# A change to a kernel

A Trainium2 kernel in raw Bass. Each change is traced through the code before it is run; then its result is given, and at the end why.

## The inputs

From the reference program:

~~~python
D_MODEL = 1024
BATCH = 1
SEQ = 512
DEPTH = 1
CHUNK = 64
Q_BLOCK = 64
ROPE_THETA = 500000.0
EPS = 1e-6
A_HEADS = 8
A_HEAD_DIM = 64
A_WIDTH = A_HEADS * A_HEAD_DIM
IDX_HEADS = 16
IDX_DIM = 64
TOPK_MAX = 256
B_HEADS = 4
B_HEAD_DIM = 128
B_WIDTH = B_HEADS * B_HEAD_DIM
CONV_WIDTH = 4
IN_SIZES = (
    A_WIDTH, A_WIDTH, A_WIDTH, A_WIDTH,
    IDX_HEADS * IDX_DIM, IDX_DIM, IDX_HEADS,
    B_WIDTH, B_WIDTH, B_WIDTH, B_WIDTH, B_WIDTH,
    B_HEADS, B_HEADS,
    D_MODEL, D_MODEL,
)
N_IN = sum(IN_SIZES)
kernel_name = 'hybrid_dsa_mlstm_gated_merge'
_drawn_inputs = setup_inputs
def setup_inputs(seed: int = 0) -> dict:
    key = jax.random.key(seed)
    ks = jax.random.split(key, 12)
    f32 = jnp.float32
    x = jax.random.normal(ks[0], (BATCH, SEQ, D_MODEL), f32)
    norm_g = 1.0 + 0.05 * jax.random.normal(ks[1], (DEPTH, D_MODEL), f32)
    w_in = jax.random.normal(ks[2], (DEPTH, D_MODEL, N_IN), f32) * D_MODEL ** -0.5
    conv_w = jax.random.normal(ks[3], (DEPTH, CONV_WIDTH, 2 * B_WIDTH), f32) * CONV_WIDTH ** -0.5
    conv_b = 0.02 * jax.random.normal(ks[4], (DEPTH, 2 * B_WIDTH), f32)
    b_igate = 0.1 * jax.random.normal(ks[5], (DEPTH, B_HEADS), f32)
    b_fgate = 3.0 + 3.0 * jax.random.uniform(ks[6], (DEPTH, B_HEADS), f32)
    head_norm_g = 1.0 + 0.05 * jax.random.normal(ks[7], (DEPTH, B_WIDTH), f32)
    w_branch_a = jax.random.normal(ks[8], (DEPTH, A_WIDTH, D_MODEL), f32) * A_WIDTH ** -0.5
    w_branch_b = jax.random.normal(ks[9], (DEPTH, B_WIDTH, D_MODEL), f32) * B_WIDTH ** -0.5
    w_out = jax.random.normal(ks[10], (DEPTH, D_MODEL, D_MODEL), f32) * D_MODEL ** -0.5
    final_norm_g = 1.0 + 0.05 * jax.random.normal(ks[11], (D_MODEL,), f32)
    return {'x': x, 'norm_g': norm_g, 'w_in': w_in, 'conv_w': conv_w, 'conv_b': conv_b,
            'b_igate': b_igate, 'b_fgate': b_fgate, 'head_norm_g': head_norm_g,
            'w_branch_a': w_branch_a, 'w_branch_b': w_branch_b, 'w_out': w_out,
            'final_norm_g': final_norm_g}
def setup_inputs(seed=0):
    import zlib
    import numpy as np
    out = dict(_drawn_inputs(seed))
    spreads = {}
    factors = {'conv_b': 8.0, 'b_igate': 8.0, 'head_norm_g': 3.752}
    for name, (base, spread) in spreads.items():
        noise = np.random.default_rng([zlib.crc32(name.encode()), seed]).standard_normal(out[name].shape)
        drawn = base * np.exp(spread * noise) if base else spread * noise
        out[name] = __import__('jax').numpy.asarray(drawn.astype(out[name].dtype))
    for name, factor in factors.items():
        out[name] = (out[name] * factor).astype(out[name].dtype)
    return out
~~~

## The kernel

This version passes the check below. Parts that the changes do not touch are left out, as marked.

~~~python
from contextlib import ExitStack
import concourse.bass as bass
from concourse import mybir
ALU = mybir.AluOpType
ACT = mybir.ActivationFunctionType
F32 = mybir.dt.float32
F32R = mybir.dt.float32r
P = 128
D_MODEL = 1024
SEQ = 512
CHUNK = 64
EPS = 1e-6
A_HEADS, A_DIM = 8, 64
IDX_HEADS, IDX_DIM = 16, 64
B_HEADS, B_DIM = 4, 128
CONV_WIDTH = 4
TOPK = min(256, SEQ // 4)
ROPE_THETA = 500000.0
ROT = A_DIM // 4
HALF = ROT // 2
WIDTH = 512
TILES = SEQ // P
KT = D_MODEL // P
KW = WIDTH // P
SIZES = (("aq", 512), ("ak", 512), ("av", 512), ("az", 512), ("iq", 1024), ("ik", 64), ("iw", 16),
         ("bq", 512), ("bk", 512), ("bv", 512), ("bz", 512), ("bo", 512), ("bi", 4), ("bf", 4),
         ("ga", 1024), ("gb", 1024))
COL = {}
N_IN = 0
for _name, _size in SIZES:
    COL[_name] = N_IN
    N_IN += _size
SMALL_A = IDX_DIM + IDX_HEADS
SMALL = SMALL_A + 2 * B_HEADS
GROUPS = ("iq0", "iq1", "aq", "ak", "bq", "bk", "bv", "av", "bo", "bz", "az")
GROUP_COL = {"iq0": COL["iq"], "iq1": COL["iq"] + WIDTH, **{n: COL[n] for n in GROUPS[2:]}}
CHAN_GROUPS = ("bq", "bk")
UNITS = [("small", 0)] + [(g, j) for g in GROUPS for j in ((3, 2, 1) if g in ("iq0", "iq1") else range(TILES))]
UNIT = {u: n for n, u in enumerate(UNITS)}
N_IQ = 6
STAGED = [u for u in UNITS if u[0] in ("iq0", "iq1", "aq", "ak")]
SLOT = 1024
N_SMALL_SLOTS = 1
GATE0 = N_SMALL_SLOTS + 4 * len(GROUPS)
OUT0 = GATE0 + 3 * KT
N_SLOTS = OUT0 + KT
DVE_SLOTS = (0, OUT0 + 2, OUT0 + 4, OUT0 + 6, OUT0 + 7)
RAW = 3
SPLIT = 8
RELUS = 4
def group_slot(g):
    return N_SMALL_SLOTS + 4 * GROUPS.index(g)
SCORES = [(i, h) for i in (3, 2, 1) for h in range(IDX_HEADS)]
ATTN = [(i, h) for i in range(TILES) for h in range(A_HEADS)]
def first_quarter(g):
    return 4 * [u[0] for u in UNITS].index(g)
def score_place(s):
    return first_quarter("iq1") + 4 + (4 * s) // 5
def plan():
    at = {}
    def put(p, *job):
        at.setdefault(p, []).append(job)
    first = {g: first_quarter(g) for g in GROUPS}
    put(first["iq0"], "small_tok")
    put(first["iq0"] + 3, "ik_chan")
    put(first["iq0"] + 8, "gate_rows", 1)
    put(first["iq0"] + 8, "gate_rows", 0)
    put(first["iq1"] + 3, "gate_cols")
    for n, u in enumerate(STAGED):
        put(4 * UNIT[u] + 4 + 2, "stage_chan", n)
    for s in range(len(SCORES)):
        put(score_place(s), "score", s)
    for h in range(B_HEADS):
# ... lines 74 to 79 left out
        for i in range(TILES):
            put(p + 4 + i, "pv_b", h, i)
    for p in range(len(ATTN) + 4):
        q = first["bo"] + p
        if p >= 4:
            put(q, "pv_a", p - 4)
        if 2 <= p < len(ATTN) + 2:
            put(q, "probs_chan", p - 2)
        if p < len(ATTN):
            put(q, "qk_a", p)
    for j in range(TILES):
# ... lines 91 to 94 left out
SIDE, FIRST = plan()
OUT_UNITS = [(i, s, slice(s * WIDTH, (s + 1) * WIDTH)) for i in range(TILES) for s in range(2)][:-1] + \
    [(TILES - 1, 1, slice(WIDTH, WIDTH + WIDTH // 2)), (TILES - 1, 2, slice(WIDTH + WIDTH // 2, 2 * WIDTH))]
LAST_SIDE = ("out_a_chan", TILES - 1)
RING_OF = {"small_tok": "tr", "ik_chan": "tr", "gate_rows": "tr", "gate_cols": "tr", "stage_chan": "tr",
           "decay_rows": "tr", "probs_chan": "tr", "out_a_chan": "tr", "out_b_chan": "tr",
           "score": "q", "qk_b": "q", "qk_a": "q", "pv_b": "o", "pv_a": "o"}
def fills():
    n = {"tr": 0, "q": 0, "o": 0}
    last = {}
    bank, before, order = {}, {}, {}
    for job in [job for p in sorted(SIDE) for job in SIDE[p]] + [LAST_SIDE]:
        order[job] = len(order)
        ring = RING_OF[job[0]]
        if job[0] == "pv_a" and ATTN[job[1]][1]:
            bank[job] = bank[("pv_a", job[1] - 1)]
            before[job] = None
# ... lines 112 to 117 left out
BANK, BEFORE, ORDER = fills()
OUT_ORDER = sorted([("out_a_chan", j) for j in range(TILES)] + [("out_b_chan", j) for j in range(TILES)],
                   key=ORDER.get)
ROUNDS = TOPK // 8
def round_plan():
    at = {}
    start = score_place(IDX_HEADS - 1) + 1
    for r in range(ROUNDS):
        at.setdefault(start + 2 * r, []).append((3, r))
    pairs = start + 2 * ROUNDS
    assert pairs > score_place(len(SCORES) - 1)
    for r in range(ROUNDS):
        at.setdefault(pairs + 3 * r, []).append((2, r))
        at.setdefault(pairs + 3 * r, []).append((1, r))
    return at
TOPK_AT = round_plan()
NO_KEY = -3.0e38
TAKEN = -3.3e38
BETWEEN = -3.15e38
MASKED = -1.0e30
def hybrid_kernel(nc, x, norm_g, w_in, conv_w, conv_b, b_igate, b_fgate, head_norm_g,
                  w_branch_a, w_branch_b, w_out, final_norm_g, ident_d, rope_d, out):
    ctx = ExitStack()
    with ctx:
        def sem(name):
            return ctx.enter_context(nc.semaphore(name))
        top = [(nc.sbuf_base + 31) // 32 * 32]
        def zone(size):
            at = top[0]
            top[0] += size
            return at
        def at(name, shape, dt, offset):
            return nc.alloc_sbuf_tensor_at(name, shape, dt, offset=offset)
        z_hhi, z_hlo = zone(16384), zone(16384)
        z_raw = zone(RAW * 4096)
        z_whi, z_wlo = zone(SPLIT * 4096), zone(SPLIT * 4096)
        z_const = zone(4096)
        z_negm = zone(2048)
        z_a = zone(18432)
        z_b = zone(6144)
        z_c = zone(16384)
        z_d = zone(8192)
        z_h = zone(12288)
        z_f = zone(16384)
        z_g1 = zone(8256)
        z_g2 = zone(8256)
        h_hi = at("h_hi", [P, KT, SEQ], F32R, z_hhi)
        h_lo = at("h_lo", [P, KT, SEQ], F32R, z_hlo)
        w_raw = at("w_raw", [P, RAW, SLOT], F32, z_raw)
        w_hi = at("w_hi", [P, SPLIT, SLOT], F32R, z_whi)
        w_lo = at("w_lo", [P, SPLIT, SLOT], F32R, z_wlo)
        o = [z_const]
        def const(name, shape, dt=F32):
            size = 4
            for n in shape[1:]:
                size *= n
            t = at(name, shape, dt, o[0])
            o[0] += (size + 31) // 32 * 32
            assert o[0] <= z_const + 4096
            return t
        ident = const("ident", [P, P])
# ... lines 179 to 194 left out
        top8 = const("top8", [P, TILES, 8])
        neg_max = const("neg_max", [P, len(ATTN)])
        p_sum = const("p_sum", [P, len(ATTN)])
        p_rec = const("p_rec", [P, len(ATTN)])
        den = const("den", [P, TILES, B_HEADS])
        bn6 = const("bn6", [P, B_HEADS, 6])
        mean_var = const("mean_var", [P, TILES, B_HEADS, 2])
        b_rstd = const("b_rstd", [P, TILES, B_HEADS])
        out_sq = const("out_sq", [P, TILES, 3])
        out_ms = const("out_ms", [P, TILES])
        out_rstd = const("out_rstd", [P, TILES])
        neg_m_hi = at("neg_m_hi", [B_HEADS, SEQ], F32R, z_negm)
        neg_m_lo = at("neg_m_lo", [B_HEADS, SEQ], F32R, z_a + 16384)
        relu = at("relu", [P, RELUS, WIDTH], F32, z_a)
        ik_hi = at("ik_hi", [P, SEQ], F32R, z_a + 10240)
        ik_lo = at("ik_lo", [P, SEQ], F32R, z_a + 12288)
        PACKED = P * TILES * (TILES + 1) // 2
        sp = at("sp", [P, 2, PACKED], F32, z_a)
        decay = at("decay", [P, 2, SEQ], F32, z_a + 10240)
        norm_b_row = at("norm_b_row", [P, WIDTH], F32, z_a + 14336)
        oa_hi = at("oa_hi", [P, KW, SEQ], F32R, z_a)
        oa_lo = at("oa_lo", [P, KW, SEQ], F32R, z_a + 8192)
        gate_ring = [at("gate_ring0", [P, WIDTH], F32, z_a + 16384), at("gate_ring1", [P, WIDTH], F32, z_negm)]
        score = at("score", [P, 3, WIDTH], F32, z_b)
        final_row = at("final_row", [P, D_MODEL], F32, z_b)
        mask0 = score[:, 0, 2 * P:3 * P]
        x_tok = at("x_tok", [P, TILES, D_MODEL], F32, z_c)
        small_chan = at("small_chan", [SMALL, SEQ], F32, z_c)
        small_tok = at("small_tok", [P, TILES, SMALL], F32, z_c + 2048)
        ik_twice = at("ik_twice", [P, TILES, P], F32, z_c + 4096)
        f_row = at("f_row", [B_HEADS, SEQ], F32, z_c + 6144)
        a_row = at("a_row", [B_HEADS, SEQ], F32, z_c + 8192)
        nm_row = at("nm_row", [B_HEADS, SEQ], F32, z_c + 10240)
        small_t = at("small_t", [P, TILES, ROT], F32, z_c + 12288)
        q_a = at("q_a", [P, KW, SEQ], F32, z_c)
        k_a = at("k_a", [P, KW, SEQ], F32, z_c + 8192)
        m_hi = at("m_hi", [P, KT, SEQ], F32R, z_c)
        m_lo = at("m_lo", [P, KT, SEQ], F32R, z_d)
        v_a = at("v_a", [P, TILES, WIDTH], F32, z_d)
        stage = at("stage", [P, 2, WIDTH], F32, z_h)
        rot_t = at("rot_t", [P, 2, A_HEADS, ROT], F32, z_h + 4096)
        U_LEN = SEQ + CONV_WIDTH
        conv_in = at("conv_in", [P, 2, U_LEN], F32, z_h + 6144)
        conv_acc = at("conv_acc", [P, 2, SEQ], F32, z_h)
        probs = at("probs", [P, 2, SEQ], F32, z_h)
        probs_t = at("probs_t", [P, 2, SEQ], F32, z_h + 4096)
        gated = at("gated", [P, 2, WIDTH], F32, z_h + 8192)
        x_norm = at("x_norm", [P, TILES, D_MODEL], F32, z_f)
        iq_parts = at("iq_parts", [P, 2, IDX_HEADS // 2, 3 * P], F32R, z_f)
        assert z_g1 == z_f + 16384
        qk_b = at("qk_b", [P, 2 * B_HEADS, SEQ], F32, z_f)
        ob_hi = at("ob_hi", [P, KW, SEQ], F32R, z_f)
        ob_lo = at("ob_lo", [P, KW, SEQ], F32R, z_f + 8192)
        v_b = at("v_b", [P, TILES, B_HEADS, B_DIM + 1], F32, z_g1)
        o_a = at("o_a", [P, TILES, WIDTH], F32, z_g1)
        cell = at("cell", [P, TILES, B_HEADS, B_DIM + 1], F32, z_g2)
        sig = at("sig", [P, 2, 2, WIDTH], F32, z_g1)
        prod = at("prod", [P, 2, 2, WIDTH], F32, z_g2)
        x_again = at("x_again", [P, TILES, D_MODEL], F32, z_hhi)
        y_tok = at("y_tok", [P, 2, D_MODEL], F32, z_hlo)
        y_norm = at("y_norm", [P, 2, D_MODEL], F32, z_hlo + 8192)
        square = at("square", [P, 2, WIDTH], F32, z_g1)
        pj = [ctx.enter_context(nc.psum_tensor(f"pj{b}", [P, WIDTH], F32)) for b in range(2)]
        tr = [ctx.enter_context(nc.psum_tensor(f"tr{b}", [P, WIDTH], F32)) for b in range(2)]
        qb = [ctx.enter_context(nc.psum_tensor(f"qb{b}", [P, WIDTH], F32)) for b in range(2)]
        ob = [ctx.enter_context(nc.psum_tensor(f"ob{b}", [P, WIDTH], F32)) for b in range(2)]
        start_banks = [pj[0], pj[1], tr[0], tr[1], qb[0], qb[1], ob[0], ob[1]]
        BANKS = {"tr": tr, "q": qb, "o": ob}
        x_in = [sem(f"x_in{j}") for j in range(TILES)]
        const_in = sem("const_in")
        late_in = sem("late_in")
        norm_row_in = sem("norm_row_in")
        final_row_in = sem("final_row_in")
        x_again_in = sem("x_again_in")
        raw_in = [sem(f"raw_in{r}") for r in range(RAW)]
        hi_made = sem("hi_made")
        lo_by_pool = sem("lo_by_pool")
        lo_by_dve = sem("lo_by_dve")
        slot_used = sem("slot_used")
        x_squared = sem("x_squared")
        x_root = sem("x_root")
        x_scaled = sem("x_scaled")
        x_turned = sem("x_turned")
        h_hi_made = sem("h_hi_made")
        h_lo_made = sem("h_lo_made")
        unit_full = sem("unit_full")
        unit_out = sem("unit_out")
        side_done = sem("side_done")
        small_copied = sem("small_copied")
        ik_ready = sem("ik_ready")
        ik_hi_made = sem("ik_hi_made")
        ik_lo_made = sem("ik_lo_made")
        iq_hi_made = sem("iq_hi_made")
# ... lines 288 to 308 left out
        zt_made = sem("zt_made")
        z_made = sem("z_made")
        probs_made = sem("probs_made")
        probs_t_made = sem("probs_t_made")
# ... lines 313 to 322 left out
        sig_used = sem("sig_used")
        branch_full = sem("branch_full")
        branch_free = sem("branch_free")
        merged = sem("merged")
        m_hi_made = sem("m_hi_made")
        m_lo_made = sem("m_lo_made")
        last_m_lo_made = sem("last_m_lo_made")
        y_added = sem("y_added")
        y_squared = sem("y_squared")
        y_ms = sem("y_ms")
        y_root = sem("y_root")
        y_rstd = sem("y_rstd")
        y_gained = sem("y_gained")
        y_scaled = sem("y_scaled")
        y_scaled_act = sem("y_scaled_act")
        stored = [sem(f"stored{b}") for b in range(2)]
        dve_step = sem("dve_step")
        act_step = sem("act_step")
        pool_step = sem("pool_step")
        block = ctx.enter_context(nc.Block())
        def slot_pos(n):
            if n < GATE0:
                return n % SPLIT
            if n < OUT0:
                return (GATE0 + 3 * ((n - GATE0) // 3 % 2) + (n - GATE0) % 3) % SPLIT
            return (n - OUT0 + GATE0 + 6) % SPLIT
        def slot_before(n):
            for m in range(n - 1, -1, -1):
                if slot_pos(m) == slot_pos(n):
                    return m
            return None
        def out_bank(m):
            return (len(UNITS) + 2 * KT + m) % 2
        def wait_lo(eng, n):
            if n in DVE_SLOTS:
                eng.wait_ge(lo_by_dve, DVE_SLOTS.index(n) + 1)
            else:
                eng.wait_ge(lo_by_pool, sum(1 for m in range(n + 1) if m not in DVE_SLOTS))
        def remainder(eng, n):
            eng.wait_ge(hi_made, n + 1)
            m, p = slot_size(n), slot_pos(n)
            eng.tensor_tensor(w_lo[:, p, 0:m], w_raw[:, n % RAW, 0:m], w_hi[:, p, 0:m].bitcast(F32),
                              ALU.subtract).then_inc(lo_by_dve if n in DVE_SLOTS else lo_by_pool, 1)
        def slot_size(n):
            return KT * SMALL if n == 0 else SLOT
        def bank_of(job):
            return BANKS[RING_OF[job[0]]][BANK[job]]
        def wait_full(eng, job):
            eng.wait_ge(side_done, ORDER[job] + 1)
        def wait_read(eng, job):
            kind = job[0]
            if kind == "small_tok":
                eng.wait_ge(small_copied, 1)
            elif kind == "ik_chan":
                eng.wait_ge(ik_lo_made, 1)
            elif kind == "gate_rows":
                eng.wait_ge(rows_read, 2 - job[1])
            elif kind == "gate_cols":
                eng.wait_ge(gate_tok_made, 1)
            elif kind == "stage_chan":
# ... lines 383 to 394 left out
            elif kind == "qk_a":
                eng.wait_ge(z_made, job[1] + 1)
            elif kind == "probs_chan":
                eng.wait_ge(probs_t_made, job[1] + 1)
            elif kind == "pv_a":
                eng.wait_ge(o_a_made, ATTN[job[1]][0] + 1)
            else:
                eng.wait_ge(o_lo, OUT_ORDER.index(job) + 1)
        def wait_unit_read(eng, u):
            if u >= len(UNITS) + 2 * KT:
                eng.wait_ge(y_added, u - len(UNITS) - 2 * KT + 1)
            elif u >= len(UNITS):
                eng.wait_ge(sig_made, u - len(UNITS) + 1)
            elif UNITS[u][0] == "bo":
                eng.wait_ge(gate_t_made, UNITS[u][1] + 1)
            elif UNITS[u][0] in ("bz", "az"):
                eng.wait_ge(zt_made, u - UNIT[("bz", 0)] + 1)
            else:
                eng.wait_ge(unit_out, u + 1)
        def wait_slot_used(eng, n):
            if n < N_SMALL_SLOTS:
                eng.wait_ge(unit_full, 1)
            elif n < GATE0:
                g, q = divmod(n - N_SMALL_SLOTS, 4)
                if q < 3:
                    eng.wait_ge(slot_used, 3 * g + q + 1)
                else:
                    eng.wait_ge(unit_full, max(u for u, v in enumerate(UNITS) if v[0] == GROUPS[g]) + 1)
            elif n < OUT0:
                c, q = divmod(n - GATE0, 3)
                if q < 2:
                    eng.wait_ge(unit_full, len(UNITS) + 2 * c + q + 1)
                else:
                    eng.wait_ge(branch_full, 2 * c + 2)
        def iq_part(job, e):
            g, j = STAGED[job[1]]
            b0 = 0 if g == "iq0" else 4
            same, other = slice(e * IDX_DIM, (e + 1) * IDX_DIM), slice((1 - e) * IDX_DIM, (2 - e) * IDX_DIM)
            cols = slice((j - 1) * P, j * P)
            return (bank_of(job)[same, :].rearrange("p (b t) -> p b t", t=P),
                    iq_parts[same, e, b0:b0 + 4, cols], iq_parts[other, e, b0:b0 + 4, cols])
        def unit_slots(u):
            g, j = UNITS[u]
            if g == "small":
                return []
            n = group_slot(g) + 4
            if g in ("iq0", "iq1"):
                return {3: [n, n + 1], 2: [n + 2], 1: [n + 3]}[j]
            if g == "az":
                return [n + j] if j < 3 else []
            return [n + j]
        @block.sync
        def _(sp):
            w_in_k = w_in.rearrange("(k p) n -> p k n", p=P)
            wa_k = w_branch_a.rearrange("(k p) n -> p k n", p=P)
            wb_k = w_branch_b.rearrange("(k p) n -> p k n", p=P)
            x_t = x.rearrange("(t p) d -> p t d", p=P)
            for j in range(TILES):
                sp.dma_start(x_tok[:, j, :], x_t[:, j, :]).then_inc(x_in[j], 16)
            def load(n):
                r = n % RAW
                if n >= RAW:
                    wait_lo(sp, n - RAW)
                raw = w_raw[:, r, :]
                if n == 0:
                    small = raw[:, 0:KT * SMALL].rearrange("p (k n) -> p k n", n=SMALL)
                    sp.dma_start(small[:, :, 0:SMALL_A], w_in_k[:, :, COL["ik"]:COL["ik"] + SMALL_A])\
                        .then_inc(raw_in[r], 16)
                    sp.dma_start(small[:, :, SMALL_A:SMALL], w_in_k[:, :, COL["bi"]:COL["bi"] + 2 * B_HEADS])\
                        .then_inc(raw_in[r], 16)
                elif n < GATE0:
                    g, q = divmod(n - N_SMALL_SLOTS, 4)
                    c = GROUP_COL[GROUPS[g]]
                    sp.dma_start(raw.rearrange("p (k n) -> p k n", n=WIDTH),
                                 w_in_k[:, 2 * q:2 * q + 2, c:c + WIDTH]).then_inc(raw_in[r], 16)
                elif n < OUT0:
                    c, q = divmod(n - GATE0, 3)
                    dst = raw.rearrange("p (k n) -> p k n", n=P)
                    if q < 2:
                        col = COL["ga" if q == 0 else "gb"] + c * P
                        sp.dma_start(dst, w_in_k[:, :, col:col + P]).then_inc(raw_in[r], 16)
                    else:
                        sp.dma_start(dst[:, 0:KW, :], wa_k[:, :, c * P:(c + 1) * P]).then_inc(raw_in[r], 16)
                        sp.dma_start(dst[:, KW:2 * KW, :], wb_k[:, :, c * P:(c + 1) * P]).then_inc(raw_in[r], 16)
                else:
                    k = n - OUT0
                    sp.dma_start(raw, w_out[k * P:(k + 1) * P, :]).then_inc(raw_in[r], 16)
            for n in range(N_SLOTS):
                load(n)
                if n == RAW - 1:
                    sp.dma_start(rope[:, :, :, :], rope_d.rearrange("(t p) a d -> p t a d", p=P)).then_inc(late_in, 16)
                    sp.dma_start(gate_bias[:, 0:B_HEADS], b_igate.partition_broadcast(P)).then_inc(late_in, 16)
                    sp.dma_start(gate_bias[:, B_HEADS:2 * B_HEADS], b_fgate.partition_broadcast(P)).then_inc(late_in, 16)
                    sp.dma_start(conv_b_col[:, :], conv_b).then_inc(late_in, 16)
                    sp.dma_start(conv_w_col[:, :, :], conv_w).then_inc(late_in, 16)
                if n == group_slot("bo"):
                    sp.wait_ge(relu_used, len(SCORES))
                    sp.dma_start(norm_b_row[:, :], head_norm_g.partition_broadcast(P)).then_inc(norm_row_in, 16)
                if n == GATE0 + 6:
                    sp.wait_ge(z_made, len(ATTN))
                    sp.dma_start(final_row[:, :], final_norm_g.partition_broadcast(P)).then_inc(final_row_in, 16)
            wait_slot_used(sp, OUT0 - 2)
            sp.dma_start(x_again[:, :, :], x_t).then_inc(x_again_in, 16)
            out_t = out.rearrange("(t p) d -> p t d", p=P)
            for i in range(TILES):
                sp.wait_ge(y_scaled, i + 1)
                sp.dma_start(out_t[:, i, 0:WIDTH], y_norm[:, i % 2, 0:WIDTH]).then_inc(stored[i % 2], 16)
            for b in range(2):
                sp.wait_ge(stored[b], 32 * TILES // 2)
        def raw_count(n):
            def dmas(m):
                return 2 if m == 0 or (GATE0 <= m < OUT0 and (m - GATE0) % 3 == 2) else 1
            return 16 * sum(dmas(m) for m in range(n % RAW, n + 1, RAW))
        @block.gpsimd
        def _(pool):
            pool.memset(one_col[:, :], 1.0)
            pool.memset(eps_col[:, 0:1], EPS)
            pool.memset(eps_col[:, 1:2], 4 * EPS).then_inc(eps_made, 1)
            pool.memset(mask0, 0.0).then_inc(pool_step, 1)
            pool.wait_ge(pool_step, 1)
            pool.memset(mask0[0:CHUNK, CHUNK:P], MASKED)
            pool.memset(conv_in[:, :, 0:CONV_WIDTH], 0.0).then_inc(pad_made, 1)
            def side(p):
                for job in SIDE.get(p, []):
                    if job[0] == "qk_b":
                        h, j = job[1:]
                        e = h * TILES + j
                        pool.wait_ge(decay_made, e + 1)
                        d = decay[:, e % 2, 0:P]
                        pool.affine_select(out=d, in_=d, compare_op=ALU.is_ge, fill=0.0, base=0,
                                           pattern=[[1, P]], channel_multiplier=-1).then_inc(decay_cut, 1)
            for n in range(N_SMALL_SLOTS, N_SMALL_SLOTS + 4):
                remainder(pool, n)
            for u, (g, j) in enumerate(UNITS):
                for n in unit_slots(u):
                    remainder(pool, n)
                for q in range(4):
                    side(4 * u + q)
                if (g, j) == ("bq", 0):
                    wait_full(pool, ("score", len(SCORES) - 1))
                    pool.memset(v_b[:, :, :, B_DIM:B_DIM + 1], 1.0).then_inc(v_ones_made, 1)
                if g == "bz":
                    if j == 0:
                        pool.wait_ge(norm_row_in, 16)
                    pool.wait_ge(zt_made, j + 1)
                    pool.tensor_tensor(gated[:, j % 2, :], gated[:, j % 2, :], norm_b_row[:, :], ALU.mult)\
                        .then_inc(zg_scaled, 1)
            for c in range(KT):
                for n in range(GATE0 + 3 * (c + 1), GATE0 + 3 * (c + 2)):
                    if n not in DVE_SLOTS:
                        remainder(pool, n)
                if c == KT - 1:
                    break
                pool.wait_ge(m_hi_made, c + 1)
                pool.tensor_tensor(m_lo[:, c, :], prod[:, c % 2, 0, :], m_hi[:, c, :].bitcast(F32), ALU.subtract)\
                    .then_inc(m_lo_made, 1)
            for n in range(OUT0 + 3, N_SLOTS):
                if n not in DVE_SLOTS:
                    remainder(pool, n)
        @block.scalar
        def _(act):
            steps = [0]
            def link(ins):
                steps[0] += 1
                ins.then_inc(act_step, 1)
                act.wait_ge(act_step, steps[0])
            act.dma_start(ident[:, :], ident_d).then_inc(const_in, 16)
            act.dma_start(norm_col[:, :], norm_g).then_inc(const_in, 16)
            act.wait_ge(eps_made, 1)
            link(act.activation(rstd[:, 0:1], eps_col[:, 0:1], ACT.Sqrt))
            for j in range(TILES):
                act.wait_ge(x_in[j], 16)
                act.activation(x_norm[:, j, :], x_tok[:, j, :], ACT.Square, accum_out=sumsq[:, j:j + 1])\
                    .then_inc(x_squared, 1)
                act.wait_ge(x_squared, j + 1)
                act.activation(rstd[:, j:j + 1], sumsq[:, j:j + 1], ACT.Sqrt, bias=eps_col[:, 0:1],
                               scale=1.0 / D_MODEL).then_inc(x_root, 1)
            def round_slot(n):
                act.wait_ge(raw_in[n % RAW], raw_count(n))
                if slot_before(n) is not None:
                    wait_slot_used(act, slot_before(n))
                m = slot_size(n)
                act.activation(w_hi[:, slot_pos(n), 0:m], w_raw[:, n % RAW, 0:m], ACT.Copy).then_inc(hi_made, 1)
            round_slot(0)
            act.wait_ge(const_in, 32)
            for k in range(KT):
                act.wait_ge(x_turned, k + 1)
                act.activation(h_hi[:, k, :], start_banks[k][:, :], ACT.Copy, scale=norm_col[:, k:k + 1])\
                    .then_inc(h_hi_made, 1)
                if k in (1, 4, 7):
                    round_slot(1 + k // 3)
            round_slot(4)
            def job_side(job):
                kind = job[0]
                if kind == "ik_chan":
                    wait_full(act, job)
                    act.activation(ik_hi[:, :], bank_of(job)[:, :], ACT.Copy).then_inc(ik_hi_made, 1)
                elif kind == "small_tok":
                    act.wait_ge(gate_in, 1)
                    link(act.activation(gate_t[:, :, :], gate_t[:, :, :], ACT.Exp, scale=-1.0))
                    act.activation(gate_t[:, :, :], gate_t[:, :, :], ACT.Ln, bias=one_col[:, 0:1])\
# ... lines 596 to 599 left out
                elif kind == "stage_chan" and STAGED[job[1]][0] in ("iq0", "iq1"):
                    wait_full(act, job)
                    for e in range(2):
                        src, hi, _ = iq_part(job, e)
                        act.activation(hi, src, ACT.Copy).then_inc(iq_hi_made, 1)
                elif kind == "stage_chan":
                    g, j = STAGED[job[1]]
# ... lines 607 to 610 left out
                    act.activation(dst[:, :, j * P:(j + 1) * P],
                                   bank_of(job)[:, :].rearrange("p (b t) -> p b t", t=P), ACT.Copy)\
                        .then_inc(qk_a_turned, 1)
                elif kind == "score":
# ... lines 615 to 632 left out
                elif kind == "pv_b":
                    h, i = job[1:]
                    wait_full(act, job)
                    act.activation(cell[:, i, h, :], bank_of(job)[:, 0:B_DIM + 1], ACT.Copy)\
                        .then_inc(cell_made, 1)
                elif kind == "qk_a":
                    s = job[1]
                    w = (ATTN[s][0] + 1) * P
                    act.wait_ge(z_made, s + 1)
                    act.activation(probs[:, s % 2, 0:w], probs[:, s % 2, 0:w], ACT.Exp, scale=-1.0,
                                   bias=neg_max[:, s:s + 1], accum_out=p_sum[:, s:s + 1])\
                        .then_inc(probs_made, 1)
                elif kind in ("out_a_chan", "out_b_chan"):
# ... lines 646 to 648 left out
                    act.activation(dst[:, :, j * P:(j + 1) * P],
                                   bank_of(job)[:, :].rearrange("p (b t) -> p b t", t=P), ACT.Copy, scale=0.5)\
                        .then_inc(o_hi, 1)
            def evacuate(u):
# ... lines 653 to 656 left out
                if g == "small":
                    act.activation(small_chan[:, :], src[0:SMALL, :], ACT.Copy).then_inc(done, 1)
                elif g in ("iq0", "iq1", "aq", "ak"):
                    n = STAGED.index((g, j))
                    if n >= 2:
                        old = ("stage_chan", n - 2)
                        wait_full(act, old)
                    act.activation(stage[:, n % 2, :], src[:, :], ACT.Copy).then_inc(done, 1)
                elif g in CHAN_GROUPS:
                    b = j + (0 if g == "bq" else B_HEADS)
                    if b == 0:
                        wait_full(act, ("stage_chan", len(STAGED) - 1))
                        act.wait_ge(late_in, 16 * 5)
                    if b >= 2:
                        act.wait_ge(conv_done, b - 1)
                    act.activation(conv_in[:, b % 2, CONV_WIDTH:], src[:, :], ACT.Copy)
                    if b >= 2:
                        act.wait_ge(qk_b_ready, b - 1)
# ... lines 675 to 677 left out
                elif g == "bv":
                    act.activation(v_b[:, j, :, 0:B_DIM], src[:, :].rearrange("p (h d) -> p h d", d=B_DIM), ACT.Copy)\
                        .then_inc(done, 1)
                elif g == "av":
                    act.activation(v_a[:, j, :], src[:, :], ACT.Copy).then_inc(done, 1)
                else:
                    n = 4 * ("bo", "bz", "az").index(g) + j
# ... lines 685 to 689 left out
            def silu_conv(b):
                act.wait_ge(conv_done, b + 1)
                act.activation(qk_b[:, b, :], conv_acc[:, b % 2, :], ACT.Silu).then_inc(qk_b_ready, 1)
            for u, (g, j) in enumerate(UNITS):
                first_job = u == UNIT[("iq0", 3)]
                if not first_job:
# ... lines 696 to 712 left out
            for c in range(KT):
                for n in range(GATE0 + 3 * (c + 1), GATE0 + 3 * (c + 2)):
                    round_slot(n)
                for s in range(2):
                    if c == KT - 1:
                        round_slot(OUT0 + 3 + 2 * s)
                    u = len(UNITS) + 2 * c + s
                    act.wait_ge(unit_full, u + 1)
                    if c >= 2:
# ... lines 722 to 725 left out
                    if c == 0 and s == 0:
                        job_side(LAST_SIDE)
                    if c == KT - 1:
                        round_slot(OUT0 + 4 + 2 * s)
                act.wait_ge(merged, c + 1)
                act.activation(m_hi[:, c, :], prod[:, c % 2, 0, :], ACT.Copy).then_inc(m_hi_made, 1)
            round_slot(OUT0 + 7)
            for m, (i, piece, cols) in enumerate(OUT_UNITS):
                width = cols.stop - cols.start
                act.wait_ge(y_added, m + 1)
                if m >= 2:
                    act.wait_ge(y_squared, m - 1)
                act.activation(square[:, m % 2, 0:width], y_tok[:, i % 2, cols], ACT.Square,
                               accum_out=out_sq[:, i, piece:piece + 1]).then_inc(y_squared, 1)
                if cols.stop == D_MODEL:
                    act.wait_ge(y_squared, m + 1)
                    act.wait_ge(y_ms, i + 1)
                    act.activation(out_rstd[:, i:i + 1], out_sq[:, i, piece:piece + 1], ACT.Sqrt,
                                   bias=out_ms[:, i:i + 1], scale=1.0 / D_MODEL).then_inc(y_root, 1)
                    act.wait_ge(y_rstd, i + 1)
                    act.wait_ge(y_gained, m + 1)
                    half = y_norm[:, i % 2, WIDTH:D_MODEL]
                    act.activation(half, half, ACT.Copy, scale=out_rstd[:, i:i + 1]).then_inc(y_scaled_act, 1)
                    act.wait_ge(y_scaled_act, i + 1)
                    act.dma_start(out.rearrange("(t p) d -> p t d", p=P)[:, i, WIDTH:D_MODEL], half)\
                        .then_inc(stored[i % 2], 16)
        @block.vector
        def _(dve):
            steps = [0]
            def link(ins):
                steps[0] += 1
                ins.then_inc(dve_step, 1)
                dve.wait_ge(dve_step, steps[0])
# ... lines 759 to 771 left out
            def rotate(dst, src, tmp, cos, sin):
                link(dve.tensor_tensor(tmp[..., 0:HALF], src[..., HALF:ROT], sin[..., 0:HALF], ALU.mult))
                link(dve.tensor_tensor(tmp[..., HALF:ROT], src[..., 0:HALF], sin[..., HALF:ROT], ALU.mult))
                link(dve.tensor_tensor(dst[..., 0:ROT], src[..., 0:ROT], cos, ALU.mult))
                return dve.tensor_tensor(dst[..., 0:ROT], dst[..., 0:ROT], tmp, ALU.add)
            def absolute(dst, src):
                return dve.scalar_tensor_tensor(out=dst, in0=src, scalar=-1.0, in1=src, op0=ALU.mult, op1=ALU.max)
# ... lines 779 to 795 left out
            def forget_log():
                dve.wait_ge(gate_ln, 1)
                dve.tensor_tensor(gate_l[:, :, B_HEADS:], gate_l[:, :, B_HEADS:], gate_t[:, :, :], ALU.subtract)\
                    .then_inc(gate_logs, 1)
# ... lines 800 to 835 left out
            def top_round(i, r):
                w = (i + 1) * P
                acc = score[:, i - 1, 0:w]
                link(dve.max(top8[:, i, :], acc))
                link(dve.match_replace(acc, top8[:, i, :], acc, TAKEN))
                if r == ROUNDS - 1:
                    link(dve.tensor_scalar(acc, acc, BETWEEN, MASKED, ALU.is_gt, ALU.mult))
            def conv(b):
                if b == 0:
                    dve.wait_ge(pad_made, 1)
                wait_unit_read(dve, UNIT[("bq", 0)] + b)
                for t in range(CONV_WIDTH - 1):
                    ins = dve.scalar_tensor_tensor(
                        out=conv_acc[:, b % 2, :], in0=conv_in[:, b % 2, t + 1:t + 1 + SEQ],
                        scalar=conv_w_col[:, b, t:t + 1], in1=conv_acc[:, b % 2, :], op0=ALU.mult, op1=ALU.add)
                    if t < CONV_WIDTH - 2:
                        link(ins)
                ins.then_inc(conv_done, 1)
            def packed(j):
                return P * (TILES * j - j * (j - 1) // 2)
            def job_side(job):
# ... lines 857 to 876 left out
                elif kind == "qk_b":
# ... lines 878 to 882 left out
                    if h >= 2 and j == 0:
                        wait_full(dve, ("pv_b", h - 2, TILES - 1))
                    dve.scalar_tensor_tensor(out=sp[:, h % 2, packed(j):packed(j) + w], in0=bank_of(job)[:, 0:w],
                                             scalar=float(B_DIM) ** -0.5, in1=decay[:, e % 2, 0:w],
                                             op0=ALU.mult, op1=ALU.mult).then_inc(sp_made, 1)
                elif kind == "qk_a":
                    s = job[1]
                    i, h = ATTN[s]
                    w = (i + 1) * P
                    mask = mask0 if i == 0 else score[:, i - 1, 0:w]
# ... lines 893 to 895 left out
                    dve.tensor_tensor_reduce(out=probs[:, s % 2, 0:w], in0=bank_of(job)[:, 0:w], in1=mask,
                                             scale=-float(A_DIM) ** -0.5, scalar=3.0e38, op0=ALU.add, op1=ALU.min,
                                             accum_out=neg_max[:, s:s + 1]).then_inc(z_made, 1)
                elif kind == "probs_chan":
                    s = job[1]
                    w = (ATTN[s][0] + 1) * P
                    wait_full(dve, job)
                    if s >= 2:
                        wait_full(dve, ("pv_a", s - 2))
                    dve.tensor_copy(probs_t[:, s % 2, 0:w], bank_of(job)[:, 0:w]).then_inc(probs_t_made, 1)
                elif kind == "pv_a":
                    s = job[1]
                    i, h = ATTN[s]
                    if h == A_HEADS - 1:
                        wait_full(dve, job)
# ... lines 911 to 926 left out
            def cell_scale():
                wait_read(dve, ("pv_b", B_HEADS - 1, TILES - 1))
                dve.wait_ge(en_made, 1)
                link(absolute(den[:, :, :], cell[:, :, :, B_DIM]))
                link(dve.tensor_tensor(den[:, :, :], den[:, :, :], en_m[:, :, :], ALU.max))
                link(dve.reciprocal(den[:, :, :], den[:, :, :]))
            def unit(u):
# ... lines 934 to 962 left out
                elif g in ("bz", "az"):
# ... lines 964 to 975 left out
                    else:
# ... lines 977 to 985 left out
                        dve.tensor_tensor(ring.rearrange("p (h d) -> p h d", d=B_DIM),
                                          ring.rearrange("p (h d) -> p h d", d=B_DIM), cell[:, j, :, 0:B_DIM],
                                          ALU.mult).then_inc(gated_made, 1)
            for u in range(len(UNITS)):
                for q in range(4):
                    p = 4 * u + q
# ... lines 992 to 996 left out
            for c in range(KT):
                if c == 0:
                    job_side(LAST_SIDE)
                if c == KT - 1:
                    for n in DVE_SLOTS[1:4]:
                        remainder(dve, n)
                for s in range(2):
                    n = 2 * c + s
                    u = len(UNITS) + n
                    wait_unit_read(dve, u)
                    dve.wait_ge(branch_full, n + 1)
                    if c >= 2:
                        dve.wait_ge(m_lo_made, c - 1)
# ... lines 1010 to 1020 left out
            dve.wait_ge(x_again_in, 16)
            dve.wait_ge(final_row_in, 16)
            for m, (i, piece, cols) in enumerate(OUT_UNITS):
                width = cols.stop - cols.start
                dve.wait_ge(unit_full, len(UNITS) + 2 * KT + m + 1)
                if piece == 0 and i >= 2:
                    dve.wait_ge(y_scaled, i - 1)
# ... lines 1028 to 1047 left out
        def _(pe):
            def three(bank, a, b, first, last):
                (a_hi, a_lo), (b_hi, b_lo) = a, b
                pe.matmul(bank, a_hi, b_hi, start=first, stop=False)
                pe.matmul(bank, a_hi, b_lo, start=False, stop=False)
                return pe.matmul(bank, a_lo, b_hi, start=False, stop=last)
            def w_part(n, a, b):
                p = slot_pos(n)
                return w_hi[:, p, a:b], w_lo[:, p, a:b]
            def h_part(k, a, b):
                return h_hi[:, k, a:b], h_lo[:, k, a:b]
# ... lines 1059 to 1065 left out
            def side(job):
# ... lines 1067 to 1127 left out
                elif kind == "qk_a":
# ... lines 1129 to 1131 left out
                    if s == 0:
                        wait_read(pe, ("stage_chan", len(STAGED) - 1))
                    r = slice((h % 2) * A_DIM, (h % 2 + 1) * A_DIM)
                    ins = pe.matmul(bank[:, 0:w], q_a[r, h // 2, i * P:(i + 1) * P], k_a[r, h // 2, 0:w],
# ... lines 1136 to 1184 left out
            for c in range(KT):
# ... lines 1186 to 1199 left out
                for s, (hi, lo) in enumerate(((ob_hi, ob_lo), (oa_hi, oa_lo))[::-1]):
# ... lines 1201 to 1203 left out
                    for k in range(KW):
                        ins = three(bank[:, :], w_part(n, (s * KW + k) * P, (s * KW + k + 1) * P),
                                    (hi[:, k, :], lo[:, k, :]), k == 0, k == KW - 1)
                    ins.then_inc(branch_full, 1)
            for m, (i, piece, cols) in enumerate(OUT_UNITS):
                wait_unit_read(pe, len(UNITS) + 2 * KT + m - 2)
                t = slice(i * P, (i + 1) * P)
                bank = pj[out_bank(m)][:, 0:cols.stop - cols.start]
                for k in range(KT):
                    if m == 0:
                        if k < KT - 1:
                            pe.wait_ge(m_lo_made, k + 1)
                        else:
                            pe.wait_ge(last_m_lo_made, 1)
                        wait_lo(pe, OUT0 + k)
                    ins = three(bank, (m_hi[:, k, t], m_lo[:, k, t]), w_part(OUT0 + k, cols.start, cols.stop),
                                k == 0, k == KT - 1)
                ins.then_inc(unit_full, 1)
_INS = ["x", "norm_g", "w_in", "conv_w", "conv_b", "b_igate", "b_fgate", "head_norm_g",
        "w_branch_a", "w_branch_b", "w_out", "final_norm_g"]
def _rope_table():
    import numpy as np
    inv = np.float32(ROPE_THETA) ** (-(np.arange(HALF, dtype=np.float32) * np.float32(2.0) / np.float32(ROT)))
    ang = np.arange(SEQ, dtype=np.float32)[:, None] * inv.astype(np.float32)[None, :]
    cos, sin = np.cos(ang), np.sin(ang)
    return np.stack([np.concatenate([cos, cos], 1), np.concatenate([-sin, sin], 1)], 1).astype(np.float32)
def kernel(**inputs):
# ... lines 1231 to 1235 left out
    def give(name, a):
        arrays[name] = a
        args.append(nc.dram_tensor(name, a.shape, mybir.dt.from_np(a.dtype), kind="ExternalInput").ap())
# ... lines 1239 to 1249 left out
    args.append(nc.dram_tensor("out_0", (SEQ, D_MODEL), F32, kind="ExternalOutput").ap())
# ... lines 1251 to 1254 left out
~~~

## The check

Each version is built for the chip and then run in the instruction-level simulator with its race detector on. The run must end, and the outputs must be finite and agree with the reference within bounds. A version can fail by a data race, a semaphore race, a deadlock, NaN or inf, wrong values, a read of memory that it has not written, or a refusal by the build. The simulator fills memory that was never written with NaN and refuses most reads of bytes that still belong to an earlier tile. The race detector takes semaphore waits and drains, with what follows from them, as order. Queue order serves between TensorE's matmuls and transposes, except in the row-tile case below; on another engine it does not order a compute instruction's write after an earlier compute instruction's read, whatever the distance. It also counts as data races, when nothing orders them, two engines on one PSUM bank and 32-partition quadrant, reads included; two matmuls from different row tiles of one tiling mode into one bank and quadrant; and two Pool instructions in which different Q7 cores both read or both write the same 16 partitions, the cores being counted from each operand's start partition. A wait on an engine's compute instruction covers its earlier compute instructions. Most reads of SBUF or PSUM bytes last written under another tensor's name are refused, padding included.

## Change 1, to the kernel above

~~~diff
--- before.py
+++ after.py
@@ -46,6 +46,7 @@
 N_SLOTS = OUT0 + KT
 DVE_SLOTS = (0, OUT0 + 2, OUT0 + 4, OUT0 + 6, OUT0 + 7)
 RAW = 3
+LATE0 = OUT0 + KT - 3
 SPLIT = 8
 RELUS = 4
 def group_slot(g):
@@ -239,6 +240,7 @@
         probs = at("probs", [P, 2, SEQ], F32, z_h)
         probs_t = at("probs_t", [P, 2, SEQ], F32, z_h + 4096)
         gated = at("gated", [P, 2, WIDTH], F32, z_h + 8192)
+        w_late = at("w_late", [P, N_SLOTS - LATE0, SLOT], F32, z_h)
         x_norm = at("x_norm", [P, TILES, D_MODEL], F32, z_f)
         iq_parts = at("iq_parts", [P, 2, IDX_HEADS // 2, 3 * P], F32R, z_f)
         assert z_g1 == z_f + 16384
@@ -266,7 +268,7 @@
         norm_row_in = sem("norm_row_in")
         final_row_in = sem("final_row_in")
         x_again_in = sem("x_again_in")
-        raw_in = [sem(f"raw_in{r}") for r in range(RAW)]
+        raw_in = [sem(f"raw_in{r}") for r in range(RAW + N_SLOTS - LATE0)]
         hi_made = sem("hi_made")
         lo_by_pool = sem("lo_by_pool")
         lo_by_dve = sem("lo_by_dve")
@@ -346,6 +348,10 @@
             if n < OUT0:
                 return (GATE0 + 3 * ((n - GATE0) // 3 % 2) + (n - GATE0) % 3) % SPLIT
             return (n - OUT0 + GATE0 + 6) % SPLIT
+        def raw_place(n):
+            return n % RAW if n < LATE0 else RAW + n - LATE0
+        def raw_slot(n):
+            return w_raw[:, n % RAW, :] if n < LATE0 else w_late[:, n - LATE0, :]
         def slot_before(n):
             for m in range(n - 1, -1, -1):
                 if slot_pos(m) == slot_pos(n):
@@ -361,7 +367,7 @@
         def remainder(eng, n):
             eng.wait_ge(hi_made, n + 1)
             m, p = slot_size(n), slot_pos(n)
-            eng.tensor_tensor(w_lo[:, p, 0:m], w_raw[:, n % RAW, 0:m], w_hi[:, p, 0:m].bitcast(F32),
+            eng.tensor_tensor(w_lo[:, p, 0:m], raw_slot(n)[:, 0:m], w_hi[:, p, 0:m].bitcast(F32),
                               ALU.subtract).then_inc(lo_by_dve if n in DVE_SLOTS else lo_by_pool, 1)
         def slot_size(n):
             return KT * SMALL if n == 0 else SLOT
@@ -452,10 +458,10 @@
             for j in range(TILES):
                 sp.dma_start(x_tok[:, j, :], x_t[:, j, :]).then_inc(x_in[j], 16)
             def load(n):
-                r = n % RAW
-                if n >= RAW:
+                r = raw_place(n)
+                if RAW <= n < LATE0:
                     wait_lo(sp, n - RAW)
-                raw = w_raw[:, r, :]
+                raw = raw_slot(n)
                 if n == 0:
                     small = raw[:, 0:KT * SMALL].rearrange("p (k n) -> p k n", n=SMALL)
                     sp.dma_start(small[:, :, 0:SMALL_A], w_in_k[:, :, COL["ik"]:COL["ik"] + SMALL_A])\
@@ -479,7 +485,11 @@
                 else:
                     k = n - OUT0
                     sp.dma_start(raw, w_out[k * P:(k + 1) * P, :]).then_inc(raw_in[r], 16)
-            for n in range(N_SLOTS):
+            for n in range(LATE0):
+                if n == OUT0:
+                    wait_full(sp, LAST_SIDE)
+                    for late in range(LATE0, N_SLOTS):
+                        load(late)
                 load(n)
                 if n == RAW - 1:
                     sp.dma_start(rope[:, :, :, :], rope_d.rearrange("(t p) a d -> p t a d", p=P)).then_inc(late_in, 16)
@@ -504,7 +514,7 @@
         def raw_count(n):
             def dmas(m):
                 return 2 if m == 0 or (GATE0 <= m < OUT0 and (m - GATE0) % 3 == 2) else 1
-            return 16 * sum(dmas(m) for m in range(n % RAW, n + 1, RAW))
+            return 16 * sum(dmas(m) for m in range(n + 1) if raw_place(m) == raw_place(n))
         @block.gpsimd
         def _(pool):
             pool.memset(one_col[:, :], 1.0)
@@ -570,11 +580,11 @@
                 act.activation(rstd[:, j:j + 1], sumsq[:, j:j + 1], ACT.Sqrt, bias=eps_col[:, 0:1],
                                scale=1.0 / D_MODEL).then_inc(x_root, 1)
             def round_slot(n):
-                act.wait_ge(raw_in[n % RAW], raw_count(n))
+                act.wait_ge(raw_in[raw_place(n)], raw_count(n))
                 if slot_before(n) is not None:
                     wait_slot_used(act, slot_before(n))
                 m = slot_size(n)
-                act.activation(w_hi[:, slot_pos(n), 0:m], w_raw[:, n % RAW, 0:m], ACT.Copy).then_inc(hi_made, 1)
+                act.activation(w_hi[:, slot_pos(n), 0:m], raw_slot(n)[:, 0:m], ACT.Copy).then_inc(hi_made, 1)
             round_slot(0)
             act.wait_ge(const_in, 32)
             for k in range(KT):
~~~

### Trace

1. The hunks in order.
- `LATE0 = OUT0 + KT - 3`: new constant.
- `w_late`: new F32 tensor `[P, N_SLOTS - LATE0, SLOT]` at `z_h`.
- `raw_in`: grows from `RAW` to `RAW + N_SLOTS - LATE0` semaphores.
- `raw_place`, `raw_slot`: map slot n to a semaphore index and a raw buffer.
- `remainder`: reads `raw_slot(n)`.
- `load`: uses `raw_place`/`raw_slot`; `wait_lo` only for `RAW <= n < LATE0`.
- SP loop: runs to `LATE0`; at `n == OUT0` waits `wait_full(sp, LAST_SIDE)` and loads the late slots.
- `raw_count`: sums over slots with the same `raw_place`.
- `round_slot`: waits on `raw_in[raw_place(n)]`, reads `raw_slot(n)`.

2. Numbers. `GROUPS` has 11 names, so GATE0 = 45, OUT0 = 45 + 24 = 69, N_SLOTS = 77, LATE0 = 74. Late slots are 74, 75, 76, with places 3, 4, 5. `DVE_SLOTS` = (0, 71, 73, 75, 76). Does `w_late` fit? 3 × 1024 × 4 = 12288 bytes, exactly `zone(12288)`, so it ends where `z_f` starts. Row 0 covers z_h+0..4096 (`probs`, `stage`, `conv_acc`), row 1 covers 4096..8192 (`probs_t`, `rot_t`, start of `conv_in`), row 2 covers 8192..12288 (`gated`, rest of `conv_in`). Three more semaphores is small growth.

3. Counts. `raw_count(0)` = 32 (two DMAs). For n = 47: (47-45) % 3 = 2, two DMAs, place 2, m = 2, 5, ..., 47, the same set as the old range. For n = 73: place 1, m = 1, 4, ..., 73, again the old set; no m ≥ 74 enters `range(n + 1)`. For n = 74, 75, 76: one DMA each on its own semaphore, count 16. No two in-flight DMAs newly share a semaphore. The final counts on `raw_in[0..2]` shrink, and no printed wait asks for the old totals.

4. The dropped `wait_lo` for 74..76. It guarded reuse of `w_raw[:, n % 3]` against `remainder(n-3)`. Those slots no longer write `w_raw`, so that hazard goes. Did later SP lines lean on it? `x_again` has its own `wait_slot_used(sp, OUT0 - 2)`: slot 67, c = 7, q = 1, `unit_full ≥ len(UNITS) + 16`, covering the last `h_hi` reads. The stores wait on `y_scaled`. Neither needs the removed waits.

5. Deadlock? SP at n = 69 waits `side_done ≥ ORDER[LAST_SIDE] + 1`. In the ACT loop, c = 0 does `round_slot(48..50)`, waits `unit_full` for the first gate unit, then `job_side(LAST_SIDE)`. So the job needs slots no later than about 50, all loaded before n = 69. Slots 69..71 are first rounded at c = 7, 72 and 73 at s = 0, 74 and 75 at s = 1, 76 after the loop. All of them are issued without waiting on anything later than `wait_lo(sp, 70)`. There is no cycle.

6. Who writes `w_late` before it is read? SP's three DMAs `sp.dma_start(raw, w_out[k * P:(k + 1) * P, :])`, k = 5, 6, 7, each a full [128, 1024] row under the name `w_late`. `round_slot(n)` waits `raw_in[3..5] ≥ 16`. `remainder` waits `hi_made ≥ n + 1`, which follows that ACT read. Pool reads slot 74 and DVE reads 75 and 76. All are SBUF F32 operands starting at partition 0, legal for each engine. `slot_pos`, `w_hi` and `w_lo` are unchanged.

7. The main question: are the late DMAs ordered after the last accesses to `z_h` under older names? What precedes them on SP: `wait_full(sp, LAST_SIDE)`, `wait_lo(sp, 65)` inside `load(68)`, and `z_made ≥ 32` at n = 51. The late loads come before `load(69)`, so `wait_lo(sp, 66)` does not count for them.

8. Chain from `wait_lo(sp, 65)`. Slot 65 is a Pool slot. Pool's remainder waits `hi_made ≥ 66`, incremented by ACT's `round_slot(65)`, at c = 5 (slots 63..65). A wait on an engine's compute instruction covers its earlier compute instructions. So every ACT instruction of the unit loop is covered: the Exp on `probs`, the `evacuate` writes, `silu_conv`, and `job_side(LAST_SIDE)` at c = 0. Every Pool instruction of its unit loop is covered too, including `pool.tensor_tensor(gated[...], gated[...], norm_b_row...)` and the `conv_in` memset.

9. DVE accesses: the `probs` write, `tensor_copy(probs_t...)`, the products on `ring`, `conv`, `rotate`. Before c = 5, ACT ran `act.wait_ge(merged, c + 1)` for c = 0..4. The increment of `merged` lies in left-out lines 1010 to 1020, inside DVE's c loop, so it is not seen. A printed link exists as well: `o_hi` at `out_a_chan` on ACT follows PE's last side job, and DVE's position is carried through PE in step 10. DVE's c loop stands after its unit loop, so a DVE increment there covers all `z_h` accesses of its unit loop.

10. PE accesses: `probs_chan` reads `probs`, `pv_a` reads `probs_t`, and the out-channel jobs turn branch outputs; the bodies of `side` are left out. `ORDER` is built from `[... SIDE[p]] + [LAST_SIDE]`, so `LAST_SIDE` has the highest index, and `side_done ≥ ORDER + 1` is met only when every side job has incremented. The Trainium skill, TensorE: Matmul & The Clock Gate, states that matmuls start and end in program order, and a transpose is a matmul. Every PE read of `probs`, `probs_t`, `stage` or `gated` is therefore complete. `pv_a` 31 is among those jobs, and it consumes DVE's last `probs_t` copy (`probs_t_made`).

11. Does anything touch `z_h` under an old name after the DMA lands, which would be a race or a foreign-name read? The gate phase uses `sig` (z_g1), `prod` (z_g2), `m_hi`/`m_lo` (z_c, z_d), `oa_*` (z_a), `ob_*` (z_f). The output phase uses `y_tok`, `y_norm`, `x_again`, `square`, `final_row`. None sits in `z_h`. Do `m_lo` or `x_norm` overlap? `m_lo` at `z_d` is [P, 8, 512] F32R = 16384 bytes, while `z_d` is `zone(8192)`. So `m_lo` spans z_d..z_d+16384, and `z_h` = z_d + 8192. Its rows 4..7 (2048 bytes each) lie at z_h+0..8192. The statement above that none sits in `z_h` is wrong for `m_lo`.

12. Following it. `w_late` row 0 overlaps `m_lo[:, 4:6]` and row 1 overlaps `m_lo[:, 6:8]`. Pool writes `m_lo[:, c, :]` after `m_hi_made ≥ c + 1`. Pool order: c = 5 does remainders 63..65, then writes `m_lo[:, 5]`. So `wait_lo(sp, 65)` orders `m_lo[:, 4]` before the DMA of slot 74, which then overwrites it. `m_lo[:, 5]` is written after remainder 65, and SP never waits on `m_lo_made` or `lo_by_pool` for 66 before `load(74)`. Pool's write waits on `hi_made ≥ 66` and `m_hi_made ≥ 6`, neither downstream of `raw_in[3]`, which is first awaited at c = 7. The DMA write to z_h+2048..4096 and Pool's write of `m_lo[:, 5, :]` are unordered. Likewise slot 75's DMA and `m_lo[:, 6]`.

13. Later consequences: `round_slot(74)` at c = 7 would read bytes last written as `m_lo`, or PE would read `m_lo[:, 4]` holding `w_late` data, a foreign-name read. Both come after the write-write conflict at c = 5 to 6.

14. Ranking. The unordered pair of writes in step 12 exists on every schedule and is met around c = 5, before any read of `w_late` (c = 7) or of `m_lo` (output phase). Only if the builder rejected nothing and the detector missed that pair would the refused read come first. The forecast is a data race between the slot 74 DMA into `w_late` and Pool's write of `m_lo[:, 5, :]`.

Verdict before the run: it fails with a data race (chance of passing: 2 in 100).

### Result

The version failed with a data race.

~~~text
RaceCondition: Single-core race (core 0)
WRITE(m_lo_107) without proper synchronization with prior op WRITE(w_late_116) that updates raw_in3 to 16, but this WRITE only waited on raw_in3 >= 0. The prior op is SDMA packets on HWDGE queue of SP (qSPDynamicHW) engines 0,1,2,3,4,5,6,7,8,9,10,11,12,13,14,15 (#89 on engine 0).
Prior Instruction I-292 :  SP DMACopy wait:S[side_done]>=207 out=[dt.float32@w_late_116_set:[[3072, 128], [1, 1024]]] in=[dt.float32@in_w_out_set+655360:[[1024, 128], [1, 1024]]] queue=qSPDynamicHW mode=Copy oob_is_err=True cce_op=AluOpType.bypass single_packet=False ant_dge_precooked=True  update:S[raw_in3]+=16
Current Instruction I-510 :  PL TensorTensor wait:S[m_hi_made]>=6 out=[dt.float32r@m_lo_107_set+2560:[[4096, 128], [1, 512]]] in=[dt.float32@prod_126_set+1024:[[2048, 128], [1, 512]], dt.float32@m_hi_106_set+2560:[[4096, 128], [1, 512]]] op=AluOpType.subtract  update:S[m_lo_made]++1
~~~

## Trying a fix

Step 12 found it: I-510 is Pool's write of `m_lo` row 5 (offset 2560, `m_hi_made` ≥ 6), I-292 the slot 74 DMA on `raw_in3`. `m_lo` stays live, so no wait helps. Late slots need other bytes; displaced `final_row` takes `w_raw` row 2 after slot 71.

~~~diff
--- before.py
+++ after.py
@@ -218,5 +218,5 @@
         gate_ring = [at("gate_ring0", [P, WIDTH], F32, z_a + 16384), at("gate_ring1", [P, WIDTH], F32, z_negm)]
         score = at("score", [P, 3, WIDTH], F32, z_b)
-        final_row = at("final_row", [P, D_MODEL], F32, z_b)
+        final_row = at("final_row", [P, D_MODEL], F32, z_raw + (LATE0 - RAW) % RAW * 4096)
         mask0 = score[:, 0, 2 * P:3 * P]
         x_tok = at("x_tok", [P, TILES, D_MODEL], F32, z_c)
@@ -241,5 +241,7 @@
         probs_t = at("probs_t", [P, 2, SEQ], F32, z_h + 4096)
         gated = at("gated", [P, 2, WIDTH], F32, z_h + 8192)
-        w_late = at("w_late", [P, N_SLOTS - LATE0, SLOT], F32, z_h)
+        assert z_b == z_a + 18432
+        w_late = [at(f"w_late{k}", [P, SLOT], F32, place)
+                  for k, place in enumerate((z_a + 16384, z_a + 20480, z_h + 8192))]
         x_norm = at("x_norm", [P, TILES, D_MODEL], F32, z_f)
         iq_parts = at("iq_parts", [P, 2, IDX_HEADS // 2, 3 * P], F32R, z_f)
@@ -352,5 +354,5 @@
             return n % RAW if n < LATE0 else RAW + n - LATE0
         def raw_slot(n):
-            return w_raw[:, n % RAW, :] if n < LATE0 else w_late[:, n - LATE0, :]
+            return w_raw[:, n % RAW, :] if n < LATE0 else w_late[n - LATE0][:, :]
         def slot_before(n):
             for m in range(n - 1, -1, -1):
@@ -501,7 +503,6 @@
                     sp.wait_ge(relu_used, len(SCORES))
                     sp.dma_start(norm_b_row[:, :], head_norm_g.partition_broadcast(P)).then_inc(norm_row_in, 16)
-                if n == GATE0 + 6:
-                    sp.wait_ge(z_made, len(ATTN))
-                    sp.dma_start(final_row[:, :], final_norm_g.partition_broadcast(P)).then_inc(final_row_in, 16)
+            wait_lo(sp, LATE0 - RAW)
+            sp.dma_start(final_row[:, :], final_norm_g.partition_broadcast(P)).then_inc(final_row_in, 16)
             wait_slot_used(sp, OUT0 - 2)
             sp.dma_start(x_again[:, :, :], x_t).then_inc(x_again_in, 16)
~~~

`m_lo` ends at z_h+8192 and `oa_lo` at z_a+16384, so the three late buffers miss both; `score` and `gate_ring0` are finished by `LAST_SIDE` and slot 65. Slot 71 is the last in `w_raw` row 2, and DVE's remainder releases it to `final_row` without a cycle. No zone grows. The remaining risk is a use of `gate_ring0` or `final_row` in left-out lines, which looks unlikely. Chance of passing: 88 in 100.

The patched version passed the check.

The pass confirms the placement: `m_lo` and the late slots no longer share bytes, which cures the fault on the program checked; the version was not run on a chip. All three late slots stay. It gives up the early load of `final_row`, which now follows slot 71's remainder in c = 7. The forecast's claim that `score` and `gate_ring0` are finished rests partly on left-out lines. The same holds for `neg_m_lo`, which also lies at z_a+16384 and which the forecast does not name.

## Why change 1 failed

The rule comes from the message: two writes to the same bytes must be ordered, and a wait on the DMA's semaphore, or on something that follows from it, orders a write after the DMA's write. The overlap comes from the code: 8 × 512 × 4 = 16384 bytes of `m_lo` in `zone(8192)`. Before the change no later tensor was written on its rows 4 to 7 while it lived.

By the code a chip would be harmed: both tensors are live together, so whichever write lands last destroys data that is read later.

The trace in hindsight. Steps 11 and 12 decided it: the oversize `m_lo`, then the exact pair. Step 11's "None sits in `z_h`" is false, as the step itself then says. Step 2's list of what `w_late` rows 0 and 1 cover omits `m_lo`. Step 8 counts the `conv_in` memset in Pool's unit loop; it stands before that loop, and the wait covers it all the same. Steps 9 and 10 rested on left-out lines (the `merged` increment, PE's `side`). Step 9's "printed link" is not fully printed: of `out_a_chan` on ACT only the copy that increments `o_hi` is shown, and any wait on PE before it lies in left-out lines 646 to 648. The result settles step 14's doubt: the race is reported before any refused read. Step 13's later faults were not seen in a run; the patched version removes their overlap.

To carry over. When a change places a tensor by hand at a zone offset, compute start plus byte size of every other tensor placed near it, since one may be larger than its zone, and compare the lifetimes of all that overlap.
